# Transformer block: two attentions, routed mixture of experts, gated layers

A Trainium2 kernel in Tile, and a series of changes to it. Each change is traced through the code, then its result is given.

The kernel keeps 256 tokens as two tiles of 128 in `X` and runs attention branches, then 32 experts in a Python loop over `e`, then two further gated layers. Each static expert gathers up to 64 tokens by one-hot matmuls, multiplies them by weights streamed through a ring of SBUF tiles, and `combine` adds the result to `X`; an expert's tokens beyond those 64 are handled by `further_block`. PSUM is shared by three tags: `bank` with four slots, `bulk` with three and `spare` with one. `BD` holds the down biases in tags `TA` and `TB` of `perm`; `down_biases` reads them, and two of the four `PP` tiles later take the same two tags. The scheduler derives all semaphores from the tile accesses, and `late` with `tc.issue_after(gu_end)` places deferred work behind an expert's gate and up matmuls.

## The inputs

The reference program's inputs, by name, type and shape:

~~~text
x: float32 [1, 256, 1024]
p: float32 [1, 1, 256, 256]
g_mix: float32 [1, 1024]
w_in: float32 [1, 1024, 4000]
moba_q_norm: float32 [1, 64]
moba_k_norm: float32 [1, 64]
mla_q_lat_norm: float32 [1, 256]
w_uq: float32 [1, 256, 768]
mla_kv_lat_norm: float32 [1, 128]
w_ukv: float32 [1, 128, 1024]
mla_q_norm: float32 [1, 96]
mla_k_norm: float32 [1, 96]
w_branch_a: float32 [1, 512, 1024]
w_branch_b: float32 [1, 512, 1024]
w_out: float32 [1, 1024, 1024]
g_ffn: float32 [1, 1024]
w_router: float32 [1, 1024, 32]
b_router: float32 [1, 32]
w_gate_up: float32 [1, 32, 1024, 2048]
b_gate_up: float32 [1, 32, 2048]
w_down: float32 [1, 32, 1024, 1024]
b_down: float32 [1, 32, 1024]
g_ple: float32 [1, 1024]
w_ple_gate: float32 [1, 1024, 1024]
w_ple_proj: float32 [1, 256, 1024]
c_2: float32 [1, 1024]
w_ada_2: float32 [2, 1024, 3072]
b_ada_2: float32 [2, 3072]
g_pre_2: float32 [2, 1024]
w_in_2: float32 [2, 1024, 3072]
w_conv_2: float32 [2, 3, 512]
w_pool_2: float32 [2, 4, 128, 128]
pool_scale_2: float32 [2, 512]
w_out_2: float32 [2, 1024, 1024]
g_post_2: float32 [2, 1024]
~~~

## The kernel

This version passes the check below. Parts that the changes do not touch are left out, as marked.

~~~python
from contextlib import ExitStack, nullcontext
import numpy as np
import concourse.bass as bass
import concourse.tile as tile
from concourse import mybir
from concourse.bass import ds
from concourse._compat import with_exitstack
F32 = mybir.dt.float32
FR = mybir.dt.float32r
BF = mybir.dt.bfloat16
I32 = mybir.dt.int32
U32 = mybir.dt.uint32
AF = mybir.ActivationFunctionType
OP = mybir.AluOpType
AX = mybir.AxisListType.X
S, D, P = 256, 1024, 128
NT, KD = S // P, D // P
H, HD, NOPE, ROPE, QK = 8, 64, 64, 32, 96
NE, DE, TOPK = 32, 1024, 4
SL = 64
NFL = NE * 3
NLIST = 16
EPS = 1e-6
NEG = -1e30
WINDOWS = (2, 4, 8, 16)
C_ID, C_TRI, C_IO, C_E, C_P = 0, 128, 256, 384, 416
C_CA, C_SA, C_CB, C_SB, C_PI, C_MASK, C_FS, C_J = 424, 488, 552, 584, 616, 680, 808, 904
C_FC = 920
C_N = 922
COLS = (("g_mix", 8), ("c_2", 8), ("mla_q_lat_norm", 2), ("mla_kv_lat_norm", 1), ("g_ffn", 8), ("g_ple", 8),
# ... lines 31 to 35 left out
V_N = _n
ROWS = (("moba_q_norm", HD), ("moba_k_norm", HD), ("mla_q_norm", QK), ("mla_k_norm", QK), ("b_router", NE))
# ... lines 38 to 41 left out
R_N = _n
def constants():
# ... lines 44 to 47 left out
    c[:, C_IO:C_IO + P] = np.tile(np.arange(SL), 2)
# ... lines 49 to 60 left out
    c[:NFL, C_FC] = np.tile(np.arange(NE), 3)
    c[:NFL, C_FC + 1] = np.repeat(np.arange(1, 4), NE) * SL
    return c
def layouts(inp):
    def by_part(n):
        if n == "g_rows":
            return inp["g_ffn"].reshape(2, P, 4).transpose(1, 2, 0).reshape(P, KD)
        v = inp[n].reshape(-1)
        if v.size == QK:
            v = np.concatenate([v[:NOPE], np.ones(P - NOPE, np.float32)])
        return v.reshape(-1, P).T
    rows = np.concatenate([inp[n].reshape(-1) for n, _ in ROWS])
    bias = inp["b_gate_up"][0].reshape(NE, 2, P, 2, 4).transpose(3, 0, 1, 2, 4).reshape(2, 1, NE, DE)
    post = np.stack([inp["g_post_2"], inp["b_ada_2"][:, 2 * D:]], 1)
    return {
# ... lines 76 to 78 left out
        "cols": np.ascontiguousarray(np.concatenate([by_part(n) for n, _ in COLS], 1)),
        "rows": np.ascontiguousarray(np.broadcast_to(rows, (P, R_N))),
        "post": np.ascontiguousarray(post),
        "bias": np.ascontiguousarray(np.broadcast_to(bias, (2, 2, NE, DE)).reshape(P, DE)),
    }
@with_exitstack
def block_kernel(ctx: ExitStack, tc: tile.TileContext, a, out, dbg=None, ne=NE):
    nc = tc.nc
    dbg = dbg or {}
    perm = ctx.enter_context(tc.tile_pool(name="perm", bufs=1))
    work = ctx.enter_context(tc.tile_pool(name="work", bufs=2))
    psum = ctx.enter_context(tc.tile_pool(name="psum", bufs=5, space=bass.MemoryType.PSUM))
    phase, early = {}, {}
    def bank():
        return psum.tile([P, 512], F32, name="bank", tag="bank", bufs=4)
    def bulk():
        return psum.tile([P, 512], F32, name="bulk", tag="bulk", bufs=3)
    def spare():
        return psum.tile([P, 512], F32, name="spare", tag="spare", bufs=1)
    def slot(tag, n=2048, dt=F32):
        return phase["pool"].tile([P, n], dt, name=tag, tag=tag, bufs=1)
    def pair(at=None):
        if at is not None:
            return at if isinstance(at, list) else (at[:, 0:1024], at[:, 1024:2048])
        if early.get("pair"):
            return early["pair"].pop(0)
        return [phase["pool"].tile([P, 1024], FR, name=n, tag=n, bufs=phase["pairs"]) for n in ("hi", "lo")]
    def raw_slot(n=1024):
        if early.get("raw"):
            return early["raw"].pop(0)
        return phase["pool"].tile([P, 1024], F32, name="raw", tag="raw", bufs=phase["raws"])
    def ada_slot(dt=F32):
        if early.get("adr"):
            return early["adr"].pop(0)
        return phase["pool"].tile([P, 1024], dt, name="adr", tag="adr", bufs=3)
    def mid(shape, dt=F32):
        return work.tile(shape, dt, name="mid", tag="mid", bufs=8)
    def small(shape, dt=F32):
        return work.tile(shape, dt, name="small", tag="small", bufs=4)
    def tiny(shape, name, dt=F32):
        return work.tile(shape, dt, name=name, tag="tiny", bufs=14)
    def show(name, ap):
        if name in dbg:
            nc.sync.dma_start(dbg[name], ap.bitcast(F32) if ap.dtype == FR else ap)
    def mm(o, l, r, start, stop):
        nc.tensor.matmul(o, l, r, start=start, stop=stop)
    def mm3(o, l, r, start, stop):
        mm(o, l[0], r[0], start, False)
        mm(o, l[0], r[1], False, False)
        mm(o, l[1], r[0], False, stop)
    def split(raw, dst, eng=None):
        nc.scalar.copy(dst[0], raw)
        n = raw.shape[-1]
        w = n if eng is None or len(raw.shape) > 2 else min(n, 512)
        for c0 in range(0, n, w):
            cs = slice(c0, min(n, c0 + w))
            (eng or nc.vector).tensor_sub(dst[1][..., cs], raw[..., cs], dst[0][..., cs].bitcast(F32))
    def load(src, cn, size=2048, at=None):
        nk = src.shape[0] // P
        kn = min(nk, size // cn)
        parts = {}
        def piece(i):
            if i not in parts:
                raw = (at[i % len(at)] if at else raw_slot())[:, :kn * cn].rearrange("p (k n) -> p k n", k=kn)
                nc.sync.dma_start(raw, src[i * kn * P:(i + 1) * kn * P].rearrange("(k p) n -> p k n", p=P))
                parts[i] = raw
            return parts[i]
        for i in range(nk // kn if not at else min(len(at), nk // kn)):
            piece(i)
        return lambda k, c0, c1: piece(k // kn)[:, k % kn, c0:c1]
    def load_rows(src, cn, r, room, lazy=False):
        blocks = src.rearrange("(b p r) n -> b p r n", p=P, r=r)
        parts, come = {}, {}
        def fetch(raw, rows, b, j):
            raw = raw.rearrange("p (r n) -> p r n", n=cn)
            for o in range(0, raw.shape[1], rows):
                nc.sync.dma_start(raw[:, o:o + rows], blocks[b, :, j + o:j + o + rows])
            for o in range(raw.shape[1]):
                parts[b, j + o] = raw[:, o]
        for b in range(src.shape[0] // (P * r)):
            j = 0
            for raw, rows in room(b):
                n = raw.shape[1] // cn
                come.update({(b, j + o): (raw, rows, b, j) for o in range(n)})
                if not lazy:
                    fetch(raw, rows, b, j)
                j += n
            assert j == r
        def get(b, j, c0, c1):
            if (b, j) not in parts:
                fetch(*come[b, j])
            return parts[b, j][:, c0:c1]
        return get
    def load_split(src, cn, order=None, room=(), eng=None, gains=None, later=None, raws=None):
        nk = src.shape[0] // P
        kn = min(nk, 1024 // cn)
        parts, room = {}, dict(room)
        for i in order or range(nk // kn):
            k0 = i * kn
            raw = ((raws or {}).get(i, raw_slot)())[:, :kn * cn]
            nc.sync.dma_start(raw.rearrange("p (k n) -> p k n", k=kn),
                              src[k0 * P:(k0 + kn) * P].rearrange("(k p) n -> p k n", p=P))
            dst = [v[:, :kn * cn] for v in pair(room.get(i))]
            if gains:
                g = vc(gains, i)
                nc.scalar.activation(dst[0], raw, AF.Copy, scale=g)
                later.append((nc.vector.scalar_tensor_tensor, dst[1], raw, g, dst[0].bitcast(F32), OP.mult, OP.subtract))
            else:
                split(raw, dst, eng[i] if isinstance(eng, list) else eng)
            parts[i] = [v.rearrange("p (k n) -> p k n", k=kn) for v in dst]
        return lambda k, c0, c1: tuple(v[:, k % kn, c0:c1] for v in parts[k // kn])
    X = perm.tile([P, NT, D], F32, name="X")
    XS = perm.tile([P, NT, D], F32, name="XS", tag="XS")
    bgu = perm.tile([P, 2 * DE], F32, name="bgu", tag="bg")
    p1 = tc.tile_pool(name="p1", bufs=1, reuse_waits="tile")
# ... lines 194 to 198 left out
    SG = [slot(s).rearrange("p (m n) -> p m n", m=8) for s in ("s6", "s7")]
    tiles["pair"] = [pair() for _ in range(6)]
    hh, hl = [slot(s, dt=FR).rearrange("p (k n) -> p k n", k=KD) for s in ("s0", "s1")]
    tiles["raw"].append(tiles["adr"].pop())
    early.update(tiles)
    VC = perm.tile([P, V_N], F32, name="VC")
    nc.scalar.dma_start(VC, a["cols"])
    w_in = a["w_in"][0]
    def vc(name, k=0, n=1):
        return VC[:, VCOL[name] + k:VCOL[name] + k + n]
    def bcol(name, k, n, w):
        return vc(name, k, n).unsqueeze(2).to_broadcast([P, n, w])
    def load_x(k0, n, room=None):
        raw = ada_slot()[:, :n * S] if room is None else room
        raw = raw.rearrange("p (k n) -> p k n", k=n)
        nc.sync.dma_start(raw, a["xT"][:, k0:k0 + n])
        for i in range(n):
            k, g = k0 + i, vc("g_mix", k0 + i)
            nc.scalar.activation(hh[:, k], raw[:, i], AF.Copy, scale=g)
            nc.vector.scalar_tensor_tensor(hl[:, k], raw[:, i], g, hh[:, k].bitcast(F32), op0=OP.mult, op1=OP.subtract)
    mhalf = perm.tile([P, 16], F32, name="mhalf")
# ... lines 220 to 222 left out
    def load_lat(k0, n):
        w = load_split(w_in[k0 * P:(k0 + n) * P, 1536:1952], 416)
        w_lat.update({k0 + i: (w, i) for i in range(n)})
# ... lines 226 to 233 left out
    XB = bgu.rearrange("p (t d) -> p t d", t=NT)
    nc.sync.dma_start(XB, x_rows)
    w_first = load_split(w_in[:, 0:256], 256)
    cst = perm.tile([P, C_N], F32, name="cst")
    nc.sync.dma_start(cst, a["cst"])
    GB = perm.tile([P, R_N], F32, name="GB")
    nc.sync.dma_start(GB, a["rows"])
    ident = cst[:, C_ID:C_ID + P]
    ones = perm.tile([P, P], F32, name="ones")
    nc.gpsimd.memset(ones, 1.0)
    onesr = perm.tile([P, P], FR, name="onesr")
    nc.gpsimd.tensor_copy(onesr, ones)
    def mean_eps(ss, n, w, eng=None):
        m = tiny([P, w], "nm")
        (eng or nc.gpsimd).tensor_scalar(m, ss, 1.0 / n, EPS, op0=OP.mult, op1=OP.add)
        return m
    def root(m):
        r = tiny(list(m.shape), "nr")
        nc.gpsimd.tensor_tensor(r, m, mhalf[:, :m.shape[1]], op=OP.pow)
        return r
    def row_rstd(src, n=D):
        ss = tiny([P, 1], "ss")
        junk = mid([P, D], BF)
        nc.scalar.activation(junk[:, :n], src, AF.Square, accum_out=ss)
        return root(mean_eps(ss, n, 1))
    QK_A = bgu.rearrange("p (t i n) -> p t i n", t=NT, i=2)
    VA, VB = [vv[:, i:i + 1024].rearrange("p (t n) -> p t n", t=NT) for i in (0, 1024)]
    yraw = XS.rearrange("p t n -> p (t n)")
    LAT = yraw[:, 0:832].rearrange("p (t n) -> p t n", t=NT)
    cT = yraw[:, 832:832 + 768].rearrange("p (k n) -> p k n", k=3)
    def hcol(t):
        return lambda k: (hh[:, k, t * P:(t + 1) * P], hl[:, k, t * P:(t + 1) * P])
    pl = [bulk() for _ in range(NT)]
    for k in range(KD):
        for t in range(NT):
            mm3(pl[t][:, :416], hcol(t)(k), w_lat[k][0](w_lat[k][1], 0, 416), k == 0, k == KD - 1)
    RS = [row_rstd(XB[:, t]) for t in range(NT)]
    for t in range(NT):
        nc.scalar.activation(LAT[:, t], pl[t][:, :416], AF.Copy, scale=RS[t])
    cact = perm.tile([P, 8], F32, name="cact")
# ... lines 274 to 276 left out
    def proj_a(dst, c0, first=None):
        for o in (0, 256):
            w = first if first and o == 0 else load_split(w_in[:, c0 + o:c0 + o + 256], 256)
            pos = [bulk(), spare() if first and o == 0 else bulk()]
            for k in range(KD):
                for t in range(NT):
                    mm3(pos[t][:, :256], hcol(t)(k), w(k, 0, 256), k == 0, k == KD - 1)
            for t in range(NT):
                nc.scalar.activation(dst[:, t, o:o + 256], pos[t][:, :256], AF.Copy, scale=RS[t])
    identb = perm.tile([P, P], BF, name="identb")
    maskb = perm.tile([P, P], BF, name="maskb")
    nc.gpsimd.tensor_copy(identb, ident)
    nc.gpsimd.tensor_copy(maskb, cst[:, C_MASK:C_MASK + P])
    def tables(T, gname, off, half_, cc, cs):
        g = GB[:, RCOL[gname] + off:RCOL[gname] + off + 2 * half_]
        for t in range(NT):
            co, si = cst[:, cc + t * half_:cc + (t + 1) * half_], cst[:, cs + t * half_:cs + (t + 1) * half_]
            nc.gpsimd.tensor_mul(T[:, t, 0, :half_], g[:, :half_], co)
            nc.gpsimd.tensor_mul(T[:, t, 0, half_:], g[:, half_:], co)
            nc.gpsimd.tensor_mul(T[:, t, 1, :half_], g[:, half_:], si)
            nc.gpsimd.tensor_scalar(T[:, t, 1, :half_], T[:, t, 1, :half_], -1.0, None, op0=OP.mult)
            nc.gpsimd.tensor_mul(T[:, t, 1, half_:], g[:, :half_], si)
        return T
    TBR = perm.tile([P, 512], F32, name="TBR", tag="TB")
    TB = [tables(TBR[:, i * 128:(i + 1) * 128].rearrange("p (t i n) -> p t i n", t=NT, i=2), n, 64, 16, C_CB, C_SB)
# ... lines 302 to 304 left out
    SP_ = perm.tile([P, NT], F32, name="SP_")
    KR = perm.tile([P, NT, ROPE], F32, name="KR")
    QKB = [v.rearrange("p (i h n) -> p i h n", i=2, h=4) for v in (QKB0, X.rearrange("p t n -> p (t n)"))]
# ... lines 308 to 329 left out
    nc.gpsimd.tensor_add(KR, KR, kr)
    def rope(dst, src, T, half_, eng=None):
        nh = src.shape[1]
        s = mid([P, 512])[:, :nh * 2 * half_].rearrange("p (h d) -> p h d", h=nh)
        nc.vector.tensor_mul(s[:, :, :half_], src[:, :, half_:], T[:, 1, None, :half_].to_broadcast([P, nh, half_]))
        nc.vector.tensor_mul(s[:, :, half_:], src[:, :, :half_], T[:, 1, None, half_:].to_broadcast([P, nh, half_]))
        (eng or nc.vector).tensor_mul(dst, src, T[:, 0, None, :].to_broadcast([P, nh, 2 * half_]))
        nc.vector.tensor_add(dst, dst, s)
    def head_root(src, hd, extra=None):
        ss, d = tiny([P, H], "ssh"), src.shape[2]
        for h0 in (0, 4):
            sq = mid([P, 4, d])
            nc.scalar.activation(sq, src[:, h0:h0 + 4], AF.Square)
            nc.vector.reduce_sum(ss[:, h0:h0 + 4], sq, axis=AX)
        if extra is not None:
            nc.vector.tensor_scalar(ss, ss, extra, None, op0=OP.add)
        return root(mean_eps(ss, hd, H)).unsqueeze(2)
    roots_a, marks = [], []
    def heads_b(t):
        QR = SG[t].rearrange("p m n -> p (m n)")[:, :2 * H * QK].rearrange("p (i h d) -> p i h d", i=2, h=H)
# ... lines 350 to 376 left out
    RSB = TBR[:, 256:512]
    pb = bulk()
    for t in range(NT):
        dg = work.tile([P, P], F32, name="dg", tag="dg", bufs=2)
# ... lines 381 to 383 left out
    TA = perm.tile([P, NT, 2, 2, HD], F32, name="TA", tag="TA")
# ... lines 385 to 389 left out
    QT_A = qkT[:, :2048].rearrange("p (i k n) -> p i k n", i=2, k=4)
# ... lines 391 to 431 left out
    def values(hp, prs, Vt, dst):
        PTs = []
        for j in range(2):
            PT = mid([P, 3, P])
# ... lines 436 to 449 left out
        nc.vector.tensor_sub(dst[1][:, hp], pt, dst[0][:, hp].bitcast(F32))
    def attention(q_of, k_of, scale, Vt, room):
        dst, prev = [u.rearrange("p (k n) -> p k n", k=4) for u in pair(room)], None
        for hp in range(4):
            prs = scores(hp, q_of, k_of, scale)
            if prev:
                values(*prev)
            prev = (hp, prs, Vt, dst)
        values(*prev)
        return dst
    proj_a(VA, 1024)
    YB = attention(lambda h, t: QKB[h // 4][:QK, 0, h % 4, t * P:(t + 1) * P],
                   lambda h, n: QKB[h // 4][:QK, 1, h % 4, 0:n], QK ** -0.5, VB,
                   perm.tile([P, NT * D], FR, name="YB", tag="XS"))
    def row64(T, h, n0, n1):
        return T[(h % 2) * 64:(h % 2) * 64 + 64, h // 2, n0:n1]
    YA = attention(lambda h, t: row64(QT_A[:, 0], h, t * P, (t + 1) * P),
                   lambda h, n: row64(QT_A[:, 1], h, 0, n), HD ** -0.5, VA, slot("s3", dt=FR))
    MODC = perm.tile([P, 2, 16], F32, name="MODC")
    def ada_acc(l, c, e):
        acc = work.tile([P, 512], F32, name="acc", tag="acc", bufs=2)
# ... lines 471 to 502 left out
    def ada_cols(l, c):
        acc, pa = ada_acc(l, c, nc.vector if l or c else nc.scalar), spare()
        for j in range(4):
            mm(pa[:, j:j + 1], acc[:, j * P:(j + 1) * P], ones[:, 0:1], True, True)
        nc.vector.tensor_add(MODC[:, l, c * 4:c * 4 + 4], pa[:, 0:4], vc("b_ada_2", l * 24 + c * 4, 4))
        if c == 3:
            nc.vector.scalar_tensor_tensor(MODC[:, l, 8:16], MODC[:, l, 8:16], 1.0, vc("g_pre_2", l * 8, 8),
                                           op0=OP.add, op1=OP.mult)
# ... lines 511 to 522 left out
    def branch_weights(n):
        ws = [load_split(a[n][0][:, c:c + 256], 256, eng=nc.gpsimd) for c in range(0, D, 256)]
        return lambda k, c0, c1: ws[c0 // 256](k, c0 % 256, c0 % 256 + c1 - c0)
    wbb = branch_weights("w_branch_b")
    wba = branch_weights("w_branch_a")
# ... lines 528 to 531 left out
    for w, y, i in ((wbb, YB, 1), (wba, YA, 0)):
        for m in range(KD):
# ... lines 534 to 537 left out
            if i == 0:
# ... lines 539 to 541 left out
                nc.gpsimd.tensor_sub(ml[:, m], ta, mh[:, m].bitcast(F32))
    nc.sync.dma_start(X, x_rows)
    XS = perm.tile([P, NT, D], F32, name="XS", tag="XS")
    yraw = XS.rearrange("p t n -> p (t n)")
    wo = load_split(a["w_out"][0], D, raws={7: lambda: yraw[:, :DE]},
                    eng=[nc.vector if k in (0, 3) else nc.gpsimd for k in range(KD)])
    wr = perm.tile([P, KD, NE], F32, name="wr")
    nc.sync.dma_start(wr, a["w_router"][0].rearrange("(k p) n -> p k n", p=P))
    nc.gpsimd.tensor_mul(wr, wr, bcol("g_ffn", 0, KD, NE))
    bg = perm.tile([P, 2 * DE], FR, name="BIAS", tag="bg")
    BIAS = bg[:, :DE]
    BD = [perm.tile([P, 512], F32, name="BD", tag="TA"), perm.tile([P, 512], F32, name="BD", tag="TB")]
    for h in range(2):
        nc.scalar.dma_start(BD[h][NE:2 * NE], a["b_down"][0, :, h * 512:(h + 1) * 512])
    ONE = bg[:, DE:DE + 2 * NE].rearrange("p (e h) -> p e h", h=2)
# ... lines 557 to 561 left out
    for q in (1, 3):
        rows = slice(q * NE, (q + 1) * NE)
        nc.vector.tensor_sub(BIAS[rows], yraw[rows, DE:], BIAS[rows].bitcast(F32))
    SW = perm.tile([P, NT, 2 * NE], F32, name="SW")
    SEL, W = SW[:, :, :NE], SW[:, :, NE:]
    RM = perm.tile([P, NT, NE], F32, name="RM")
# ... lines 568 to 570 left out
    def half_T(t, h):
        pt, XT = bank(), mid([P, 4, P])
        for k in range(4):
            nc.tensor.transpose(pt[:, k * P:(k + 1) * P], X[:, t, (h * 4 + k) * P:(h * 4 + k + 1) * P], ident)
        (nc.vector.tensor_copy if h else nc.scalar.copy)(XT, pt.rearrange("p (k n) -> p k n", k=4))
        return XT
    def logits(XT, h, pl):
        for k in range(4):
            mm(pl[:, :NE], XT[:, k], wr[:, h * 4 + k], h == 0 and k == 0, h == 1 and k == 3)
    def route(t, ss, pl):
        m = tiny([P, 1], "m2")
# ... lines 582 to 586 left out
        top, idx, ixf = tiny([P, 8], "top"), tiny([P, 8], "idx", U32), tiny([P, TOPK], "ixf")
        nc.vector.max(out=top, in_=lg)
        nc.vector.max_index(out=idx, in_max=top, in_values=lg)
        nc.vector.tensor_copy(ixf, idx[:, :TOPK])
# ... lines 591 to 596 left out
        if t:
            mm(pc[:, :NE], ones, SEL[:, 0], False, True)
        R = tiny([P, NE], "R")
        nc.vector.scalar_tensor_tensor(R, pc[:, :NE], 1000.0, SEL[:, t], op0=OP.add, op1=OP.mult)
# ... lines 601 to 610 left out
    def out_product(k, t, h):
        mm3(pos[t][h], (mh[:, k, t * P:(t + 1) * P], ml[:, k, t * P:(t + 1) * P]), wo(k, h * 512, (h + 1) * 512),
            k == 0, k == KD - 1)
# ... lines 614 to 618 left out
    for t in range(NT):
        ss, XTs = tiny([P, 2], "ssr"), []
        for h in range(2):
# ... lines 622 to 626 left out
            if h == 0:
                nc.gpsimd.tensor_scalar(ss[:, 0:1], ss[:, 0:1], 1.0 / D, EPS, op0=OP.mult, op1=OP.add)
            XTs.append(half_T(t, h))
            if t == 0:
                pl = pl if h else bulk()
# ... lines 632 to 642 left out
    LST = perm.tile([P, 2, NLIST], F32, name="LST")
    LSI = perm.tile([P, NLIST + 1], I32, name="LSI")
    def further_list():
        pc = bank()
        for t in range(NT):
            mm(pc[:, :NE], ones, SEL[:, t], t == 0, t == NT - 1)
        cnt = tiny([P, NE], "cnt")
        nc.vector.tensor_copy(cnt, pc[:, :NE])
        flag = small([P, 3, NE])
        nc.vector.tensor_tensor(flag, cnt[:, None, :].to_broadcast([P, 3, NE]),
                                cst[:, C_FS:C_FS + NFL].rearrange("p (s e) -> p s e", s=3), op=OP.is_gt)
        fl = flag.rearrange("p s e -> p (s e)")
        pt = bank()
        nc.tensor.transpose(pt[:NFL, :P], fl, ident)
        flT = small([P, P])
        nc.vector.tensor_copy(flT[:NFL], pt[:NFL, :P])
        pp = bank()
        mm(pp[:NFL, 0:1], cst[:NFL, C_TRI:C_TRI + NFL], flT[:NFL, 0:1], True, True)
        mm(pp[:, 128:129], flT[:NFL], ones[:NFL, 0:1], True, True)
        pos, oh = tiny([P, 1], "pos"), tiny([P, NLIST], "oh")
        nc.vector.scalar_tensor_tensor(pos[:NFL], pp[:NFL, 0:1], 1.0, flT[:NFL, 0:1], op0=OP.add, op1=OP.mult)
        nc.vector.tensor_scalar(pos[:NFL], pos[:NFL], -1.0, None, op0=OP.add)
        nc.vector.tensor_scalar(oh[:NFL], cst[:NFL, C_J:C_J + NLIST], pos[:NFL], None, op0=OP.is_equal)
        pl = bank()
        for i in range(2):
            mm(pl[:, i * NLIST:(i + 1) * NLIST], cst[:NFL, C_FC + i:C_FC + i + 1].to_broadcast([NFL, P]), oh[:NFL], True, True)
        nc.vector.tensor_copy(LST, pl[:, :2 * NLIST].rearrange("p (i n) -> p i n", i=2))
        nc.vector.tensor_copy(LSI[:, :NLIST], pl[:, :NLIST])
        nc.vector.tensor_copy(LSI[:, NLIST:NLIST + 1], pp[:, 128:129])
    def down_biases():
        WT = small([P, NT, P])
        for t in range(NT):
            pt = bank()
            nc.tensor.transpose(pt[:2 * NE, :P], SW[:, t], ident)
            nc.vector.tensor_copy(WT[NE:2 * NE, t], pt[NE:2 * NE, :P])
            for h in range(2):
                pb = bank()
                mm(pb, WT[NE:2 * NE, t], BD[h][NE:2 * NE], True, True)
                xv = X[:, t, h * 512:(h + 1) * 512]
                nc.vector.tensor_add(xv, xv, pb)
    def places(ow, t, q):
        return ow[:, t, 0::3] if q == 0 else ow[:, t, 1:3]
    def gather(rank, wgt, q, ow):
        OH = work.tile([P, NT, SL], F32, name="OH", tag="OH", bufs=2)
        pX = bulk()
        for t in range(NT):
            nc.vector.tensor_scalar(OH[:, t], io64, rank(t), None, op0=OP.is_equal)
        for t in range(NT):
            for g in range(2):
                mm(pX[g * SL:(g + 1) * SL], OH[:, t], XS[:, t, g * 512:(g + 1) * 512], t == 0, t == NT - 1)
        XT = mid([P, 512])
# ... lines 694 to 697 left out
        XG = mid([P, 4, 2, SL])
# ... lines 699 to 704 left out
    def turn(ow):
        pT = bank()
        for i in range(2):
            for t in range(NT):
                nc.tensor.transpose(pT[:, (i * NT + t) * P:(i * NT + t + 1) * P],
                                    ow[:, t, 2 * i:2 * i + 2].rearrange("p c n -> p (c n)"), ident)
        OT, ws = mid([P, 2, S], FR), tiny([P, 2], "ws")
        p3_ = pT.rearrange("p (i n) -> p i n", i=2)
        nc.vector.tensor_scalar(OT, p3_, 0.0, None, op0=OP.is_gt)
        nc.vector.reduce_sum(ws, p3_, axis=AX)
        return OT, ws
    late = []
    def weights(gu_src, dn_src, room, lazy=False):
        return load_rows(gu_src, 2 * DE, 4, room, lazy), load_rows(dn_src, D, 8, lambda b: room(2), lazy)
    def expert(XG, q, biassel, gu, dn, Y, between):
        pG, pU = bank(), bank()
        for i, pb in enumerate((pG, pU)):
            mm(pb, biassel, BIAS[:, i * 512:(i + 1) * 512], True, False)
        for k in range(KD):
            b, j = k // 4, k % 4
            for i, pb in enumerate((pG, pU)):
                w = gu(b, j, i * DE, (i + 1) * DE).rearrange("p (n h j) -> p n h j", h=2, j=4)
                for h in range(2):
                    mm(pb[h * SL:(h + 1) * SL], XG[:, j, b], w[:, :, h], False, k == KD - 1)
        gu_end = nc.cur_bb.bb.instructions[-1]
        g_, u, sg = mid([P, 512]), mid([P, 512]), mid([P, 512])
        nc.vector.tensor_scalar(g_, pG, 7.0, None, op0=OP.min)
        nc.vector.tensor_scalar(u, pU, 7.0, -7.0, op0=OP.min, op1=OP.max)
        nc.scalar.activation(sg, g_, AF.Sigmoid, scale=1.702)
        nc.vector.scalar_tensor_tensor(u, u, 1.0, g_, op0=OP.add, op1=OP.mult)
        nc.vector.tensor_mul(u, u, sg)
        with tc.issue_after(gu_end):
            while late:
                late.pop()()
            OT, ws = between()
        ph = bank()
# ... lines 741 to 755 left out
        return OT, ws
    def combine(OT, Y, alone=False):
        for t in range(NT):
            for h in range(2):
                pc, sl = bulk(), slice(h * SL, (h + 1) * SL) if alone else slice(0, P)
                for i in range(2):
                    mm(pc, OT[sl, h, t * P:(t + 1) * P], Y[sl, i, h], i == 0, i == 1)
                xv = X[:, t, h * 512:(h + 1) * 512]
                nc.vector.tensor_add(xv, xv, pc)
    def ow_tile():
        return outs.tile([P, NT, 4, SL], F32, name="OW", tag="OW", bufs=2)
    def y_tile():
        return outs.tile([P, 2, 2, 512], FR, name="Y", tag="Y", bufs=1)
    def rank_of(e):
        return lambda t: RM[:, t, e:e + 1], lambda t: W[:, t, e:e + 1]
    pair_ = {}
    def static_expert(e, XG):
        q, nxt = e % 2, []
        def between():
            if e + 1 < ne:
                if q:
                    pair_["next"] = ow_tile()
                nxt.append(gather(*rank_of(e + 1), 1 - q, pair_["next" if q else "ow"]))
            return (pair_["OT"], pair_["ws"]) if q else turn(pair_["ow"])
        if q == 0:
            pair_["Y"] = y_tile()
        bs = sel[e % 2]
        nc.gpsimd.tensor_copy(bs, ONE[:, e, :, None].bitcast(F32).to_broadcast([P, 2, SL]))
        gu, dn = weights(a["w_gate_up"][0, e], a["w_down"][0, e], ring_room(e))
        pair_["OT"], pair_["ws"] = expert(XG, q, bs.rearrange("p h n -> p (h n)"), gu, dn, pair_["Y"], between)
        if q:
            OT, Y = pair_["OT"], pair_["Y"]
            if e + 1 < ne:
                late.append(lambda: combine(OT, Y))
                pair_["ow"] = pair_["next"]
            else:
                combine(OT, Y)
        return nxt[0] if nxt else None
    def further_block(j):
        ej = nc.sync.value_load(LSI[0:1, ds(j, 1)], min_val=0, max_val=NE - 1)
        es = work.tile([P, 4], F32, name="esel", bufs=1)
        nc.vector.tensor_copy(es[:, 0:1], LST[:, 0, ds(j, 1)])
        nc.vector.tensor_copy(es[:, 1:2], LST[:, 1, ds(j, 1)])
        eqe = work.tile([P, NE], F32, name="eqe", bufs=1)
        nc.vector.tensor_scalar(eqe, cst[:, C_E:C_E + NE], es[:, 0:1], None, op0=OP.is_equal)
        rw = work.tile([P, 2, NT], F32, name="rw", bufs=1)
        pick = work.tile([P, 2, NT, NE], F32, name="pick", bufs=1)
        for i, src in enumerate((RM, W)):
            nc.vector.tensor_mul(pick[:, i], src, eqe[:, None, :].to_broadcast([P, NT, NE]))
            nc.vector.reduce_sum(rw[:, i], pick[:, i], axis=AX)
        nc.vector.tensor_scalar(rw[:, 0], rw[:, 0], es[:, 1:2], None, op0=OP.subtract)
# ... lines 807 to 812 left out
        XG = gather(lambda t: rw[:, 0, t:t + 1], lambda t: rw[:, 1, t:t + 1], 0, ow)
        gu, dn = weights(a["w_gate_up"][0, ds(ej, 1)].rearrange("o d n -> (o d) n"),
                         a["w_down"][0, ds(ej, 1)].rearrange("o d n -> (o d) n"),
                         lambda b: [(further[i % 2][:, :2048], 1 if b < 2 else 2) for i in range(4)], lazy=True)
        OT, _ = expert(XG, 0, bs.rearrange("p h n -> p (h n)"), gu, dn, Y, lambda: turn(ow))
        combine(OT, Y, alone=True)
    p1.__exit__(None, None, None)
    outs_ = tc.tile_pool(name="outs", bufs=1, reuse_waits="tile")
# ... lines 821 to 823 left out
    def ring_of(n, size):
        if ring:
            ring["pool"].__exit__(None, None, None)
        ring["pool"] = tc.tile_pool(name=f"ring{n}", bufs=1, reuse_waits="tile")
        ring.update(tiles=ring["pool"].__enter__(), n=n, size=size, next=0)
    def ring_tile():
        ring["next"] += 1
        return ring["tiles"].tile([P, ring["size"]], F32, name="raw2", tag=f"raw2_{(ring['next'] - 1) % ring['n']}")
    def ring_room(e):
        def room(b):
            rows = 8192 // (D if b == 2 else 2 * DE)
            if e < 2:
                return [(ring_tile(), rows // 2) for _ in range(2)]
            return [(ring_tile(), rows // 4 if e == ne - 1 and b else rows)]
        return room
    ready = gather(*rank_of(0), 0, pair_["ow"])
    for e in range(ne):
        if e == 0:
            ring_of(8, 4096)
        elif e == 2:
            ring_of(4, 8192)
            ring_tile(), ring_tile()
        if e == max(ne - 4, 0):
            pr = ring_tile()
            wpp, pT_ = load(a["w_ple_proj"][0], D, at=[pr[:, :2048]]), pr[:, 2048:2560].rearrange("p (k n) -> p k n", k=2)
            nc.sync.dma_start(pT_, a["pT"])
        ready = static_expert(e, ready)
        if e == max(ne - 4, 0):
            PP = [[perm.tile([P, 512], F32, name="PP", tag=n) for n in ("TA", "TB")],
                  [work.tile([P, 512], F32, name="PP", tag="acc", bufs=2) for _ in range(2)]]
            for t in range(NT):
                for h in range(2):
                    po = spare()
                    for k in range(2):
                        mm(po, pT_[:, k, t * P:(t + 1) * P], wpp(k, h * 512, (h + 1) * 512), k == 0, k == 1)
                    nc.scalar.copy(PP[t][h], po)
        if e == min(18, ne - 1):
            down_biases()
        if e == min(22, ne - 2):
            further_list()
    ring["pool"].__exit__(None, None, None)
    outs_.__exit__(None, None, None)
    p3 = tc.tile_pool(name="p3", bufs=1, reuse_waits="tile")
    phase.update(pool=p3.__enter__(), raws=5, pairs=6)
    N_PUW = 4 * (16 + S) + 4 * S
    room = [slot("se", dt=FR), slot("Yh", dt=FR)]
    further = [slot("sd")]
    tiles = {"raw": [raw_slot() for _ in range(5)], "adr": []}
    tiles["raw"] += [ada_slot() for _ in range(3)]
    further.append(slot("sc", N_PUW))
    tiles["pair"] = [pair() for _ in range(6)]
    early.update(tiles)
    Y_far = slot("Yl", dt=FR).rearrange("p (i h n) -> p i h n", i=2, h=2)
    ow_far = slot("sb")[:, :NT * 4 * SL].rearrange("p (t c n) -> p t c n", t=NT, c=4)
    lows = []
    wg = load_split(a["w_ple_gate"][0], D, room=enumerate(room), gains="g_ple", later=lows)
    n = nc.values_load(LSI[0:1, NLIST:NLIST + 1], min_val=0, max_val=NLIST)
    with tc.If(n > 0):
# ... lines 882 to 886 left out
    for l in range(2):
        nc.sync.dma_start(wp[:, l].rearrange("p (g n) -> p g n", g=4), a["w_pool_2"][l].rearrange("g c d -> c g d"))
    def wide(s, dt=FR):
        return slot(s, N_PUW if s in ("sa", "sc") else 2048, dt)
    def h_pair(*ss):
        return [wide(s)[:, :2048].rearrange("p (k n) -> p k n", k=KD) for s in ss]
    def split_T(t, dst, src, scale_of=None, bias_of=None):
        ts = slice(t * P, (t + 1) * P)
        for k0 in (0, 4):
            pt = bank()
            p = pt.rearrange("p (k n) -> p k n", k=4)
            for k in range(4):
                nc.tensor.transpose(p[:, k], src(k0 + k), ident)
            turned = nc.cur_bb.bb.instructions[-1]
            hi, lo = [d[:, k0:k0 + 4, ts] for d in dst]
            if scale_of is None:
                nc.scalar.copy(hi, p)
# ... lines 904 to 914 left out
        return turned
    def products(ks, f, turned, late, free=None, behind=None):
        rounds = [(k, h) for k in ks[:4] for h in range(2)] + [(k, h) for h in range(2) for k in ks[4:]]
        n = len(rounds) if free is None else free
        for k, h in rounds[:min(n, len(rounds) - late)]:
            f(k, h)
        if behind is not None:
            with tc.issue_after(behind):
                for k, h in rounds[n:-late]:
                    f(k, h)
        with tc.issue_after(turned):
            for k, h in rounds[-late:]:
                f(k, h)
    h3 = h_pair("sa", "sb")
    rs3 = []
    def low(i):
        f, lo, raw, g, hi, o0, o1 = lows[i]
        if i < 2:
            nc.gpsimd.tensor_scalar(raw, raw, g, None, op0=OP.mult)
            for c in (0, 512):
                nc.gpsimd.tensor_sub(lo[:, c:c + 512], raw[:, c:c + 512], hi[:, c:c + 512])
        else:
            f(lo, raw, g, hi, op0=o0, op1=o1)
    for i in range(4):
        low(i)
    for t in range(NT):
        split_T(t, h3, lambda k: X[:, t, k * P:(k + 1) * P])
        if t == 0:
            for i in range(4, 8):
                low(i)
        rs3.append(row_rstd(X[:, t]))
    def sum_sq(t, ss):
        return lambda h: nc.scalar.activation(mid([P, 512], BF), X[:, t, h * 512:(h + 1) * 512], AF.Square,
                                              accum_out=ss[:, h:h + 1])
    roots, halved, summed = [], [], []
    def normed(l, t, ss, hm):
        summed.append(nc.cur_bb.bb.instructions[-1])
        m, m2 = mean_eps(ss[:, 0:1], D, 1), tiny([P, 1], "m2")
        nc.gpsimd.tensor_scalar(m2, ss[:, 1:2], 1.0 / D, m, op0=OP.mult, op1=OP.add)
        r = root(m2)
        roots.append(nc.cur_bb.bb.instructions[-1])
        xs = []
        for c0 in (0, 512):
            xs.append(mid([P, 512]))
            nc.vector.tensor_scalar(xs[-1], X[:, t, c0:c0 + 512], r, None, op0=OP.mult)
        turned = split_T(t, hm, lambda k: xs[k // 4][:, (k % 4) * P:(k % 4 + 1) * P], lambda k: MODC[:, l, 8 + k:9 + k],
                         lambda k: MODC[:, l, k:k + 1])
        halved.append(nc.cur_bb.bb.instructions[-1])
        return turned
    def gates_of(l):
        room = [[(0, perm.tile([P, 2048], FR, name="more", tag="bg")), (1, [ada_slot(FR) for _ in range(2)])], [], []]
        return [load_split(a["w_in_2"][l][:, c0:c0 + 256], 256, room=room[i], eng=nc.vector if i else nc.gpsimd)
                for i, c0 in enumerate((3 * 512, 3 * 512 + 256, 5 * 512))]
    hm = h_pair("sc", "sd")
# ... lines 969 to 972 left out
        def ple(k, h):
            mm3(pos[h], tuple(v[:, k, t * P:(t + 1) * P] for v in h3), wg(k, h * 512, (h + 1) * 512), k == ks[0], k == ks[-1])
# ... lines 975 to 990 left out
    for l in range(2):
        wi = a["w_in_2"][l]
        s_pu, s_post, s_y = (("sa", "sb", "se"), ("sc", "sd", "sb"))[l]
        G, GP = XS[:, :, :512], perm.tile([P, NT, 256], F32, name="GP", tag="TA")
        for t in range(NT):
            for dst, ws in ((G[:, t], wgs[:2]), (GP[:, t], wgs[2:])):
                n = 256 * len(ws)
                po, sg = bulk()[:, :n], mid([P, n])
                with tc.issue_after(turned) if t == 0 and len(ws) == 1 else nullcontext():
                    for o, w in enumerate(ws):
                        for k in range(KD):
# ... lines 1002 to 1005 left out
        def gate(dst, g, j):
            pt = bank()[:, :S]
            for t in range(NT):
                nc.tensor.transpose(pt[:, t * P:(t + 1) * P], g[:, t, j * P:(j + 1) * P], ident)
            nc.vector.tensor_mul(dst, dst, pt)
        def project(part, js=(0, 2), first=None):
            for j in js:
                c0 = part * 512 + j * P
                w = first if first and j == js[0] else load_split(wi[:, c0:c0 + 256], 256)
                pos = [bulk() for _ in range(2)]
                for k in range(KD):
                    for i in range(2):
                        mm3(pos[i][:, :S], w(k, i * P, (i + 1) * P), (hm[0][:, k], hm[1][:, k]), k == 0, k == KD - 1)
                for i in range(2):
                    yield j + i, pos[i][:, :S]
        def wcv(i, j):
            return vc("w_conv_2", l * 12 + i * 4 + j)
        PUW = wide(s_pu, F32)
        PU = PUW[:, :4 * (16 + S)].rearrange("p (j n) -> p j n", j=4)
        PW = PUW[:, 4 * (16 + S):].rearrange("p (j n) -> p j n", j=4)
# ... lines 1026 to 1040 left out
        Y = slot(s_y).rearrange("p (k n) -> p k n", k=KD)
# ... lines 1042 to 1056 left out
        CU = PU[:, :, 16:]
# ... lines 1058 to 1072 left out
        GATE = post[:, 1]
# ... lines 1074 to 1090 left out
            def project_out(k, h):
                mm3(pos[h], (Yh[:, k, t * P:(t + 1) * P], Yl[:, k, t * P:(t + 1) * P]), wo(k, h * 512, (h + 1) * 512),
                    k == ks[0], k == ks[-1])
# ... lines 1094 to 1121 left out
_INS = ["x", "w_in", "w_uq", "w_ukv", "w_branch_a", "w_branch_b", "w_out", "w_router", "w_gate_up", "b_gate_up",
        "w_down", "b_down", "w_ple_gate", "w_ple_proj", "w_ada_2", "w_in_2", "w_pool_2", "w_out_2"]
def kernel(**inputs):
# ... lines 1125 to 1131 left out
    for name, v in given.items():
        arrays[f"in_{name}_dram"] = v
        args[name] = nc.dram_tensor(f"in_{name}_dram", v.shape, mybir.dt.from_np(v.dtype), kind="ExternalInput").ap()
    out = nc.dram_tensor("out_0_dram", (1, S, D), F32, kind="ExternalOutput").ap()
# ... lines 1136 to 1140 left out
~~~

## The check

Each version is built for the chip and then run in the instruction-level simulator with its race detector on. The run must end, and the outputs must be finite and agree with the reference within bounds. A version can fail by a data race (a PSUM bank conflict among them), a semaphore race, a deadlock, NaN or inf, wrong values, a read of memory that it has not written, or a refusal by the build. The simulator fills memory that was never written with NaN and refuses most reads of bytes that still belong to an earlier tile. Tile gives a tile its slot at its first write; tiles of one tag take their slots in the order in which the code first writes them, while other ready work may be reordered; a deadlock over slots is found when the kernel is built.

## Change 1, to the kernel above

~~~diff
--- before.py
+++ after.py
@@ -842,13 +842,12 @@
             ring_of(8, 4096)
         elif e == 2:
             ring_of(4, 8192)
-            ring_tile(), ring_tile()
-        if e == max(ne - 4, 0):
+        if e == max(ne - 2, 0):
             pr = ring_tile()
             wpp, pT_ = load(a["w_ple_proj"][0], D, at=[pr[:, :2048]]), pr[:, 2048:2560].rearrange("p (k n) -> p k n", k=2)
             nc.sync.dma_start(pT_, a["pT"])
         ready = static_expert(e, ready)
-        if e == max(ne - 4, 0):
+        if e == max(ne - 2, 0):
             PP = [[perm.tile([P, 512], F32, name="PP", tag=n) for n in ("TA", "TB")],
                   [work.tile([P, 512], F32, name="PP", tag="acc", bufs=2) for _ in range(2)]]
             for t in range(NT):
~~~

The change removes the two unused `ring_tile()` calls made when the ring becomes four tiles of 8192, and moves the `w_ple_proj` and `pT` loads and the `PP` products from expert `ne - 4` to expert `ne - 2`. Two things are to be checked: whether each new ring tile is written only after expert 1 has read the old tiles beneath it, and whether `pr` keeps its bytes until the `PP` matmuls have read them.

The two removed `ring_tile()` results were never written, so they held no slot; they only moved `ring["next"]` from 0 to 2. Experts 2 on now start at `raw2_0`. Experts 0 and 1 took six 4096-wide tiles each, which leaves expert 1 in `raw2_6`, `raw2_7` and `raw2_0` to `raw2_3` of the closed pool. Its reads are all traced in iteration 1, before `ring_of(4, 8192)`. An old tile's release depends on every accessor, and a fetch into its bytes waits for that release. Expert 1 reads nothing that expert 2 fetches, so the wait ends.

Experts 2 to 29 take 28 × 3 = 84 tiles, and 84 % 4 = 0 makes `pr` a `raw2_0` tile. Expert 30 takes `raw2_1` to `raw2_3`; expert 31's first gate/up tile is the next `raw2_0` and waits for the eight `PP` matmuls. Those write `spare`, drained by `nc.scalar.copy(PP[t][h], po)` into `TA` and `TB`, whose holder `BD` is last read by `down_biases()` after expert 18, and into the two `acc` slots, which no other printed line of the expert loop takes. No link needs expert 31, so `pr` keeps its bytes and is then released.

Verdict: it passes the check.

Result: the version passed the check.

## Change 2, to the kernel above

~~~diff
--- before.py
+++ after.py
@@ -842,7 +842,6 @@
             ring_of(8, 4096)
         elif e == 2:
             ring_of(4, 8192)
-            ring_tile(), ring_tile()
         if e == max(ne - 4, 0):
             pr = ring_tile()
             wpp, pT_ = load(a["w_ple_proj"][0], D, at=[pr[:, :2048]]), pr[:, 2048:2560].rearrange("p (k n) -> p k n", k=2)
~~~

The change removes the two `ring_tile()` calls whose results are unused after `ring_of(4, 8192)`, so the experts from 2 on start at tag `raw2_0` instead of `raw2_2`. Two things are to be checked: whether the first 8192-wide tiles are written only after expert 1 has read the 4096-wide tiles beneath them, and whether `pr` holds its slot until the `PP` matmuls have read `wpp` and `pT_`.

Closing the first ring frees eight tiles of 4096 floats, 8 × 16 KiB = 128 KiB per partition; the new ring needs 4 × 32 KiB, the same. Expert 1 used old tags `raw2_6`, `raw2_7`, `raw2_0`, `raw2_1` for gate/up and `raw2_2`, `raw2_3` for down. All its reads are traced before `ring_of(4, 8192)`, each old tile's release depends on all its accessors, and a fetch into reused bytes waits for the release. Expert 1's own work takes nothing from expert 2's weights, since `gather` reads `XS`, so starting at `raw2_0` costs waiting and no more.

Experts 2 to 27 take 26 × 3 = 78 tiles, and 78 % 4 = 2, so `pr` is a `raw2_2` tile. Expert 28 takes `raw2_3`, `raw2_0` and `raw2_1`. The next `raw2_2` tile is expert 29's first, which waits until the eight `PP` matmuls have read `wpp` and `pT_`. Their results go through `spare` into `PP`; `TA` and `TB` were last read as `BD` after expert 18. No step there waits for expert 29, so `pr` stays intact and its slot comes free.

Verdict: it passes the check.

Result: the version passed the check.

## Change 3, on top of change 2

~~~diff
--- before.py
+++ after.py
@@ -669,9 +669,9 @@
         nc.vector.tensor_copy(LST, pl[:, :2 * NLIST].rearrange("p (i n) -> p i n", i=2))
         nc.vector.tensor_copy(LSI[:, :NLIST], pl[:, :NLIST])
         nc.vector.tensor_copy(LSI[:, NLIST:NLIST + 1], pp[:, 128:129])
-    def down_biases():
+    def down_biases(ts):
         WT = small([P, NT, P])
-        for t in range(NT):
+        for t in ts:
             pt = bank()
             nc.tensor.transpose(pt[:2 * NE, :P], SW[:, t], ident)
             nc.vector.tensor_copy(WT[NE:2 * NE, t], pt[NE:2 * NE, :P])
@@ -771,6 +771,8 @@
     pair_ = {}
     def static_expert(e, XG):
         q, nxt = e % 2, []
+        if e == ne - 1:
+            late.append(lambda: down_biases((1,)))
         def between():
             if e + 1 < ne:
                 if q:
@@ -856,8 +858,8 @@
                     for k in range(2):
                         mm(po, pT_[:, k, t * P:(t + 1) * P], wpp(k, h * 512, (h + 1) * 512), k == 0, k == 1)
                     nc.scalar.copy(PP[t][h], po)
-        if e == min(18, ne - 1):
-            down_biases()
+        if e == min(18, ne - 2):
+            down_biases((0,))
         if e == min(22, ne - 2):
             further_list()
     ring["pool"].__exit__(None, None, None)
~~~

The change makes `down_biases` take the token tiles to process, calls it for tile 0 after expert `min(18, ne - 2)`, and appends the call for tile 1 to `late` at expert `ne - 1`. Two things are to be checked: whether the `PP` tiles can take tags `TA` and `TB` without waiting on a later read of `BD`, and whether `late` adds the bias to `X[:, 1]` exactly once.

`BD` occupies `TA` and `TB` of `perm`, one slot each. It is read for tile 0 after expert 18 and for tile 1 inside expert 31, where `while late:` runs under `tc.issue_after(gu_end)`. Two of the `PP` tiles ask for the same tags after expert 28, so `nc.scalar.copy(PP[t][h], po)` for the first pair waits on the read in expert 31. Its `po` keeps the only `spare` slot, the second `po` cannot be written, and six of the eight matmuls that read `pr` stay blocked.

`pr` is ring tile 26 × 3 = 78, tag `raw2_2`; expert 28 takes `raw2_3`, `raw2_0` and `raw2_1`. Expert 29's first gate/up tile needs `raw2_2` and waits for `pr`. Its down weights sit unread in `raw2_0`, the tag of expert 31's first gate/up tile (88 % 4 = 0). Expert 31 cannot finish its gate/up matmuls, so `gu_end` and the last `BD` read never come.

As to `late`, one closure is appended at `e == ne - 1` and popped once, a single addition to each half of `X[:, 1]`. It lies inside the circle, and the build deadlocks.

Verdict: it deadlocks.

Result: the version deadlocked.

~~~text
DeadlockException: Deadlock detected!
Tile raw2_5995 (needed by I-5996, InstDMACopy from kernel.py::155) is waiting for a slot of tag 'raw2_2' of pool 'ring4' (bufs=1); all of that tag's slots are held by raw2_5847.
Tile spare_5982 (needed by I-5983, InstMatmult from kernel.py::124) is waiting for a slot of tag 'spare' (without tag= or offset=, a tile's tag is its name) of pool 'psum' (bufs=1); all of that tag's slots are held by spare_5978.
Tile PP_5974 (needed by I-5981, InstTensorCopy from kernel.py::860) is waiting for a slot of tag 'TA' of pool 'perm' (bufs=1); all of that tag's slots are held by BD_2426.
Tile raw2_6099 (needed by I-6100, InstDMACopy from kernel.py::155) is waiting for a slot of tag 'raw2_3' of pool 'ring4' (bufs=1); all of that tag's slots are held by raw2_5997.
[cut]
~~~
